# A change to a kernel

A Trainium2 kernel in raw Bass. Each change is traced through the code before it is run; then its result is given, and at the end why.

## The inputs

From the reference program:

~~~python
D_MODEL = 1024
BATCH = 1
SEQ = 1024
DEPTH = 1
N_MLA_HEADS = 4
MLA_NOPE_DIM = 64
MLA_ROPE_DIM = 32
MLA_QK_DIM = MLA_NOPE_DIM + MLA_ROPE_DIM
MLA_V_DIM = 64
MLA_Q_RANK = 384
MLA_KV_RANK = 256
MLA_WIDTH = N_MLA_HEADS * MLA_V_DIM
N_FOX_HEADS = 4
FOX_HEAD_DIM = 64
FOX_WIDTH = N_FOX_HEADS * FOX_HEAD_DIM
FOX_FORGET_BIAS_INIT = 3.0
S5_GROUPS = 16
S5_GROUP_CH = 16
S5_STATE = 64
S5_WIDTH = S5_GROUPS * S5_GROUP_CH
N_BRANCHES = 3
BRANCH_WIDTH = 256
D_FF = 2816
CONV_WIDTH = 3
Q_BLOCK = 128
ROPE_THETA = 10000.0
NORM_EPS = 1e-6
NEG_INF = -1e30
IN_WIDTHS = (MLA_Q_RANK, MLA_KV_RANK, MLA_ROPE_DIM,
             FOX_WIDTH, FOX_WIDTH, FOX_WIDTH, N_FOX_HEADS,
             S5_WIDTH, N_BRANCHES * D_MODEL)
D_IN = sum(IN_WIDTHS)
kernel_name = "hybrid_mla_fox_s5_gated_trunk"
~~~

The reference program's inputs, by name, type and shape:

~~~text
x: float32 [1, 1024, 1024]
positions: int32 [1, 1024]
attn_norm_g: float32 [1, 1024]
w_in: float32 [1, 1024, 4772]
q_lat_norm_g: float32 [1, 384]
w_uq: float32 [1, 384, 4, 96]
kv_lat_norm_g: float32 [1, 256]
w_ukv: float32 [1, 256, 4, 128]
mla_q_norm_g: float32 [1, 96]
mla_k_norm_g: float32 [1, 96]
fox_q_norm_g: float32 [1, 64]
fox_k_norm_g: float32 [1, 64]
fox_f_bias: float32 [1, 4]
s5_lambda_re: float32 [1, 16, 64]
s5_lambda_im: float32 [1, 16, 64]
s5_b_re: float32 [1, 16, 64, 16]
s5_b_im: float32 [1, 16, 64, 16]
s5_c_re: float32 [1, 16, 16, 64]
s5_c_im: float32 [1, 16, 16, 64]
s5_d: float32 [1, 16, 16]
s5_log_step: float32 [1, 16]
s5_w_glu: float32 [1, 256, 256]
s5_b_glu: float32 [1, 256]
w_branch: float32 [1, 3, 256, 1024]
w_out: float32 [1, 1024, 1024]
ffn_norm_g: float32 [1, 1024]
w_up: float32 [1, 1024, 5632]
ffn_conv_w: float32 [1, 3, 5632]
w_down: float32 [1, 2816, 1024]
~~~

## The kernel

This version passes the check below. Parts that the changes do not touch are left out, as marked.

~~~python
from contextlib import ExitStack
import math
import numpy as np
import concourse.bass as bass
from concourse import mybir
F32 = mybir.dt.float32
F32R = mybir.dt.float32r
BF16 = mybir.dt.bfloat16
I32 = mybir.dt.int32
ALU = mybir.AluOpType
ACT = mybir.ActivationFunctionType
AX = mybir.AxisListType
P = 128
T, D, KD = 1024, 1024, 8
TT = T // P
BANK = 512
Q_RANK, KV_RANK = 384, 256
H, NOPE, ROPE = 4, 64, 32
QK = NOPE + ROPE
VD = 64
FH, FD = 4, 64
GR, GC, ST = 16, 16, 64
# ... lines 23 to 27 left out
KR = FD + 2 * FH + 2
# ... lines 29 to 32 left out
C_U = C_F + FH
# ... lines 34 to 52 left out
        self.gpsimd, self.sync, self.done, self.glu_scalar = gpsimd, sync, done, glu_scalar
# ... lines 54 to 61 left out
def setup(nc, ctx, ins):
# ... lines 63 to 86 left out
    m.ident = m.sb("ident", [P, P])
# ... lines 88 to 98 left out
    m.ps = ctx.enter_context(nc.psum_tensor("ps", [P, 8, BANK], F32))
    m.h_hi = cols(m.R, 0, KD, T)
    m.h_lo = cols(m.R, KD * T, KD, T)
    m.dve_step, m.pool_step = (Chain(ctx.enter_context(nc.semaphore(n))) for n in ("dve_step", "pool_step"))
# ... lines 103 to 105 left out
    m.scr_act = nc.dram_tensor("scr_act", (FF // P, P, T), F32, kind="Internal").ap()
    m.scr_lat = nc.dram_tensor("scr_lat", (P, TT * 672), F32, kind="Internal").ap()
    return m
def f32(ap):
    return ap.bitcast(F32)
class NormAndTurn:
    def __init__(self, m, tag, gain, squares_to, scaled_to):
        self.m, self.gain, self.squares_to, self.scaled_to = m, gain, squares_to, scaled_to
        self.rows = cols(m.F, 0, TT, D)
        self.sq_done, self.ms_done, self.rstd_done, self.scaled, self.turned, self.hi_done, self.done = (
            m.sem(f"{tag}_{n}") for n in ("sq", "ms", "rstd", "scaled", "turned", "hi", "lo"))
        self.ssq, self.rstd, self.expo = m.stat[:, 0:TT], m.stat[:, 8:8 + TT], m.stat[:, 16:16 + TT]
    def square(self, act, i):
        self.m.nc.scalar.activation(self.squares_to(i), self.rows[:, i, :], ACT.Square,
                                    accum_out=self.ssq[:, i:i + 1]).then_inc(self.sq_done, 1)
        act.wait_ge(self.sq_done, i + 1)
    def mean(self, dve, i):
        dve.wait_ge(self.sq_done, i + 1)
        self.m.nc.vector.tensor_scalar(self.ssq[:, i:i + 1], self.ssq[:, i:i + 1], 1.0 / D, EPS, ALU.mult, ALU.add).then_inc(self.ms_done, 1)
# ... lines 125 to 131 left out
    def scale(self, dve, i):
        dve.wait_ge(self.rstd_done, i + 1)
        self.m.nc.vector.tensor_scalar(self.scaled_to[:, i, :], self.rows[:, i, :], self.rstd[:, i:i + 1], None, ALU.mult).then_inc(self.scaled, 1)
    def keep_busy(self, n):
# ... lines 136 to 172 stand in the diff
    vec_in, row_in, vec_turned, vec_done, const = (m.sem(n) for n in ("vec_in", "row_in", "vec_turned", "vec_done", "const"))
    nrm = NormAndTurn(m, "attn", m.g_attn, lambda i: cols(m.R, 31744, D), cols(m.F, 0, TT, D))
    x_in = [m.sem(f"x_in{i}") for i in range(TT)]
    chunks = [(0, 420), (C_U, GR * GC)]
    PAIR = (420, 932)
    NW, PW, UW = 420, BANK, GR * GC
    ROW = 448
    HALF = KD // 2
# ... lines 181 to 184 left out
    RAW_AT = (13600, 15648, 11552)
    raw = [cols(m.F, at, HALF, NW) for at in RAW_AT[:2]]
    raw_u = [cols(m.F, at, HALF, UW) for at in RAW_AT[:2]]
    quarter = [cols(m.F, at, HALF, PW) for at in RAW_AT]
    W0 = 2 * KD * T
    S_AT = (W0, W0 + 2 * HALF * BANK)
    B_AT = (S_AT[1] + 2 * HALF * BANK, S_AT[1] + 2 * HALF * BANK + 2 * HALF * PW)
    s_hi, s_lo = ([cols(m.R, at + e * HALF * BANK, HALF, BANK) for at in S_AT] for e in range(2))
    s_sum = [cols(m.plain_in_r(f"pair_sum{i}", at + HALF * BANK, HALF * BANK), 0, HALF, BANK) for i, at in enumerate(S_AT)]
    spare = cols(m.F, 17696, 2, BANK)
    lat_junk = m.vecs[:, P:3 * P].bitcast(BF16)
    b_hi, b_lo = ([cols(m.R, at + e * HALF * PW, HALF, PW) for at in B_AT] for e in range(2))
# ... lines 197 to 203 stand in the diff
    lat_ssq, lat_expo, lat_rstd = m.stat[:, 24:40], m.stat[:, 40:56], m.statb[:, 0:2 * TT]
# ... lines 205 to 214 stand in the diff
        return a[:, HALF * inner:HALF * inner + HALF, BANK * tokens:BANK * tokens + BANK]
    PAIR_A = {1: [part(a, 0, 0) for a in (m.h_hi, m.h_lo)], 2: [part(a, 0, 1) for a in (m.h_hi, m.h_lo)],
              4: [part(a, 1, 1) for a in (m.h_hi, m.h_lo)]}
# ... lines 218 to 221 left out
    def b_split(n):
        return FIRST_SPLITS + n + 1
    def mm_of(j, t=3):
        return 4 * JOBS.index(j) + t + 1
# ... lines 226 to 239 left out
    def copied(n):
        return sum(len(pieces(i // TT, i % TT)) for i in range(n % 2, n + 1, 2))
# ... lines 242 to 254 left out
    scaled = m.fox_scaled = m.sem("fox_scaled")
    m.fox_bias = m.sem("fox_bias")
    m.fox_gain = [m.colv[:, 155 + i:156 + i] for i in range(2)]
# ... lines 258 to 267 stand in the diff
            sp.dma_start(m.scr_lat[:, cut], m.lat[:, 4 * half:4 * half + 4, :].rearrange("p a b -> p (a b)")).then_inc(m.lat_out, 16)
# ... lines 269 to 281 stand in the diff
            n = v.shape[1]
            sp.dma_start(m.rowg[:, at:at + n], v[0].partition_broadcast(P)).then_inc(row_in, 16)
            at += n
        for i, v in enumerate((m.ins["fox_q_norm_g"], m.ins["fox_k_norm_g"])):
# ... lines 286 to 292 stand in the diff
        load_quarter(1, 1, 2)
        sp.wait_ge(w_lo_done, b_split(1))
        load_quarter(0, 1, 1)
# ... lines 296 to 305 stand in the diff
        m.gate_fill.load(sp)
        sp.wait_ge(out_act, copied(tiles - 2))
        sp.wait_ge(out_dve, copied(tiles - 1))
        sp.dma_start(m.scr_u.rearrange("(t p) c -> p t c", p=P), m.u).then_inc(m.u_out, 16)
    def fox_power(pool, n):
        t = FOX_ORDER[n]
        at = slice(t * ndim, (t + 1) * ndim)
        pool.wait_ge(ms_done, n + 1)
        nc.gpsimd.tensor_tensor(rstd[:, at], ssq[:, at], flat(half_power)[:, 0:ndim], ALU.pow).then_inc(rstd_done, 1)
    def gpsimd(pool):
        m.pool_step.on(pool)
        m.pool_step(nc.gpsimd.memset(m.ident[:], 0.0))
# ... lines 318 to 347 left out
    def tensor(pe):
# ... lines 349 to 351 left out
        for j in range(CONV):
            nc.tensor.transpose(m.ps[:, 5, j * P:j * P + 44], m.vecs[0:44, j * P:(j + 1) * P], m.ident[0:44, 0:44])
        nc.tensor.transpose(m.ps[:, 5, 3 * P:3 * P + 67], m.vecs[0:67, 0:P], m.ident[0:67, 0:67]).then_inc(vec_turned, 1)
        def product(c, t, k, bank):
            width = chunks[c][1]
            hi, lo = (a[:, k, t * P:(t + 1) * P] for a in (m.h_hi, m.h_lo))
            wh, wl = w_hi[c % 2][:, k, 0:width], w_lo[c % 2][:, k, 0:width]
            o = m.ps[:, bank, 0:width]
            nc.tensor.matmul(o, hi, wh, start=(k == 0), stop=False)
            nc.tensor.matmul(o, hi, wl, start=False, stop=False)
            mm = nc.tensor.matmul(o, lo, wh, start=False, stop=(k == KD - 1))
# ... lines 363 to 385 stand in the diff
                pe.wait_ge(sum_lo, SUM_LO[j])
            hi, lo = PAIR_A[j]
            wh, wl = b_hi[1 - n % 2], b_lo[1 - n % 2]
            for t in range(4):
                if j == 2:
                    pe.wait_ge(out_act if t % 2 == 0 else out_dve, copied(4 + t))
# ... lines 392 to 395 left out
                o, cut, opens = m.ps[:, PAIR_BANK[j] + t, 0:PW], slice(t * P, (t + 1) * P), j in (1, 2, 7, 3)
                for k in range(HALF):
# ... lines 398 to 400 left out
                mm.then_inc(pair_mm, 1)
        for t in range(TT):
# ... lines 403 to 405 left out
            else:
                pe.wait_ge(out_act if n % 2 == 0 else out_dve, copied(n - 4))
            for k in range(KD):
                if t == 0 and k % HALF == 0:
                    pe.wait_ge(w_lo_done, b_split(6) + 1 + k // HALF)
# ... lines 411 to 416 left out
        pe.wait_ge(out_act, copied(LAST + 4))
        pe.wait_ge(out_dve, copied(LAST + 5))
    def scalar(act):
# ... lines 420 to 422 left out
        at = 44
        for v in (m.ins["attn_norm_g"], m.ins["ffn_norm_g"], m.ins["q_lat_norm_g"], m.ins["kv_lat_norm_g"], m.ins["s5_b_glu"]):
# ... lines 425 to 442 stand in the diff
                act.wait_ge(pair_mm, mm_of(JOBS[n - 2]))
            nc.scalar.activation(b_hi[1 - n % 2], quarter[RAW_OF[n]], ACT.Copy).then_inc(w_hi_done, 1)
        def sum_high(z, made, after, parts):
            act.wait_ge(sums_made, made)
            act.wait_ge(*after)
            for to, src in parts:
                nc.scalar.activation(to, src, ACT.Copy).then_inc(sum_hi, 1)
        def copy_block(j, tokens, half):
            for t in range(4):
                act.wait_ge(pair_mm, mm_of(j, t))
                for to, first, width in pair_pieces(half, 4 * tokens + t):
                    nc.scalar.activation(to, m.ps[:, PAIR_BANK[j] + t, first:first + width], ACT.Copy).then_inc(pair_copied, 1)
                yield
# ... lines 456 to 462 stand in the diff
            for i, (a, b) in enumerate(lat_parts):
# ... lines 464 to 468 left out
        def fox_square(n):
            t = FOX_ORDER[n]
            act.wait_ge(pair_added, adds((t // 4, 1), t % 4))
# ... lines 472 to 499 stand in the diff
            next(p1), next(p1), next(p1)
# ... lines 501 to 510 left out
            sum_high(0, 3, (pair_mm, mm_of(7)), ((s_hi[0][:, 0:2], spare),))
# ... lines 512 to 517 left out
            sum_high(1, 5, (pair_mm, mm_of(6)), ((s_hi[1], s_sum[1]),))
            p5 = copy_block(5, 0, 1)
            for t in range(4):
# ... lines 521 to 527 stand in the diff
            act.wait_ge(z_done, 1)
# ... lines 529 to 535 stand in the diff
                    nc.scalar.activation(to, m.ps[:, 4 + n % 4, first:first + width], ACT.Copy).then_inc(out_act, 1)
# ... lines 537 to 540 left out
            if n == TT - 1:
                pair()
    def vector(dve):
        step = m.dve_step.on(dve)
        V = nc.vector
# ... lines 546 to 583 left out
        def fox_scale(n):
            t = FOX_ORDER[n]
            dve.wait_ge(rstd_done, n + 1)
            if n == 0:
# ... lines 588 to 598 stand in the diff
        def b_sum(n, to, x, y, op):
            if n:
                dve.wait_ge(b_sums, n)
# ... lines 602 to 608 stand in the diff
                ins = V.tensor_tensor(to, to, a21[1][:, cut], ALU.subtract)
# ... lines 610 to 619 left out
        def third_sum(cut, to):
            step(V.tensor_tensor(to, a21[0][:, cut], a22[0][:, cut], ALU.add))
            step(V.tensor_tensor(to, to, a21[1][:, cut], ALU.add))
            V.tensor_tensor(to, to, a22[1][:, cut], ALU.add).then_inc(sums_made, 1)
        def fourth_sum():
            z = s_sum[1]
            dve.wait_ge(pair_mm, mm_of(6))
# ... lines 627 to 633 left out
        def add_block(j, tokens, half, t, after):
            dve.wait_ge(pair_mm, mm_of(j, t))
            dve.wait_ge(pair_copied, copies(after, t))
            for to, first, width in pair_pieces(half, 4 * tokens + t):
                V.tensor_tensor(to, m.ps[:, PAIR_BANK[j] + t, first:first + width], to, ALU.add).then_inc(pair_added, 1)
# ... lines 639 to 650 left out
        def pair():
            low, high, whole = slice(0, 2), slice(2, 4), slice(0, 4)
# ... lines 653 to 660 left out
            sum_low(1, 3, whole, s_sum[1])
# ... lines 662 to 668 stand in the diff
            lat_scales(0)
            split_b(4)
            dve.wait_ge(pair_mm, mm_of(7))
# ... lines 672 to 677 left out
            sum_low(1, 6, whole, s_sum[1])
# ... lines 679 to 685 stand in the diff
            lat_scales(1)
# ... lines 687 to 693 left out
            forget_logs()
# ... lines 695 to 741 stand in the diff
            if n in SUMS_AT:
# ... lines 743 to 747 left out
            if n % 2 == 1:
                dve.wait_ge(prod, n + 1)
                for to, first, width in pieces(n // TT, n % TT):
                    nc.vector.tensor_copy(to, m.ps[:, 4 + n % 4, first:first + width]).then_inc(out_dve, 1)
            if n == TT - 1:
                pair()
            if n == LAST + 5:
# ... lines 755 to 761 stand in the diff
        self.m = m
        self.banks = [banks[i % len(banks)] for units, banks in plan for i in range(2 * units)]
        self.count = len(self.banks) // 2
        at = 2 * KD * T
        self.raw, self.stage = cols(m.F, 17920, KD, P), cols(m.F, 17408, BANK)
        at += 12 * T
        self.w_hi = [cols(m.R, at + 2 * i * T, KD, P) for i in range(2)]
        self.w_lo = [cols(m.R, at + (2 * i + 1) * T, KD, P) for i in range(2)]
        self.w_in, self.hi, self.lo, self.half_mm, self.out, self.stored = (
            m.lasting_sem(f"gate_{n}") for n in ("w_in", "hi", "lo", "mm", "out", "stored"))
        self.at = {"pe": 0, "act": 0}
        self.copied = self.split = self.loaded = self.saved = 0
        self.w_src = m.ins["w_in"][0].rearrange("(k p) n -> p k n", p=P)
    def load(self, sp):
        u, self.loaded = self.loaded, self.loaded + 1
        if u < self.count:
# ... lines 778 to 780 left out
            sp.dma_start(self.raw, self.w_src[:, :, C_G + n * D + d * P:C_G + n * D + (d + 1) * P]).then_inc(self.w_in, 16)
# ... lines 782 to 793 left out
    def tensor(self, pe, n):
        m, nc = self.m, self.m.nc
        for i in range(self.at["pe"], self.at["pe"] + n):
# ... lines 797 to 805 left out
            src = (m.h_hi, m.h_lo, m.h_hi)[which]
# ... lines 807 to 865 left out
    hi = slice(VD * (h % 2), VD * (h % 2) + VD)
    lo = slice(VD - VD * (h % 2), 2 * VD - VD * (h % 2))
    return vv[h][:, :, hi], vv[h][:, :, lo]
class Attention:
    def __init__(self, m, tag, kd, q_of, k_of, vv, q_t, k_t, p_buf, pt, osum, branch, ready, fill, table, gain=None, v_ready=None, numbers=None, rows_ready=None, later=None):
        self.m, self.kd, self.q_of, self.k_of, self.vv, self.q_t, self.k_t = m, kd, q_of, k_of, vv, q_t, k_t
        self.p_buf, self.pt, self.osum, self.branch, self.ready, self.fill = p_buf, pt, osum, branch, ready, fill
        self.opening, self.table, self.gain, self.v_ready = OPENING[branch], table, gain, v_ready
# ... lines 874 to 881 left out
        self.S = [m.ps[:, 2 * i:2 * i + 2, :].rearrange("p b n -> p (b n)") for i in range(2)]
        fills = [(w, 0, 0) for w in "qk"]
# ... lines 884 to 886 left out
        self.fills = fills
        self.upto = {f[:2]: n + 1 for n, f in enumerate(fills)}
        self.at = {f: n for n, f in enumerate(fills)}
# ... lines 890 to 912 left out
    def turn(self, pe, f):
        nc, m, x = self.m.nc, self.m, self.fills[f]
        if f >= 2:
            pe.wait_ge(self.lo, f - 1)
        bank = m.ps[:, 4 + f % 2, :]
        if x[0] == "p":
            _, s, a, n = x
            for j in range(n):
                tr = nc.tensor.transpose(bank[:, j * P:(j + 1) * P], self.p_buf[s % 2][:, (a + j) * P:(a + j + 1) * P], m.ident[:])
        else:
            what, h, half = x
            if h == 0:
                self.ready(pe, what, half)
            elif self.rows_ready:
                self.rows_ready(pe, what, h)
            src = self.q_of if what == "q" else self.k_of
            for j in range(4):
                tr = nc.tensor.transpose(bank[0:self.kd, j * P:(j + 1) * P], src(h, 4 * half + j), m.ident[:])
        tr.then_inc(self.turned, 1)
# ... lines 932 to 938 left out
        S = self.S[s % 2]
# ... lines 940 to 947 left out
    def values(self, pe, n):
# ... lines 949 to 956 left out
        first, second = self.kept_at(2 * p), self.kept_at(2 * p + 1)
        o = m.ps[:, 6, (p % 2) * 2 * P:(p % 2 + 1) * 2 * P].rearrange("p (t q) -> p t q", q=P)
        last = 2 * p + 1
        for j in range(last + 1):
            tiles, to = (slice(first, second + 1, second - first), o) if j < last else (slice(second, second + 1), o[:, 1:2, :])
# ... lines 962 to 1000 left out
    def place(self, f):
# ... lines 1002 to 1006 left out
        what, h, half = x
        to = self.q_t if what == "q" else self.k_t
        return [t[0:self.kd, half * BANK:(half + 1) * BANK] for t in to], self.m.ps[0:self.kd, 4 + f % 2, :]
    def split_hi(self, act, f):
# ... lines 1011 to 1019 left out
        (hi, _), src = self.place(f)
        gain = self.gain["qk".index(x[0])] if self.gain and x[0] in "qk" else 1.0
        self.m.nc.scalar.activation(hi, src, ACT.Copy, scale=gain).then_inc(self.hi, 1)
    def exponent(self, act, s):
# ... lines 1024 to 1030 left out
        self.m.nc.scalar.activation(self.p_buf[b][:, 0:keys], self.S[b][:, 0:keys], ACT.Exp, bias=self.nmax[:, b:b + 1],
                                    scale=1.0 if self.mask_of(s) is None else -1.0, accum_out=self.rsum[:, b:b + 1]).then_inc(self.exped, 1)
    def out_rows(self, g):
        h, half = divmod(g, 2)
# ... lines 1035 to 1038 left out
        h, half, main, other = self.out_rows(g)
# ... lines 1040 to 1044 left out
        h, half, _, _ = self.out_rows(g)
# ... lines 1046 to 1087 left out
        S, least, mask = self.S[b][:, 0:keys], self.nmax[:, b:b + 1], self.mask_of(s)
# ... lines 1089 to 1095 left out
        V = self.m.nc.vector
# ... lines 1097 to 1101 left out
        (hi, lo), src = self.place(f)
        dve.wait_ge(self.hi, f + 1)
        what = self.fills[f][0]
        if self.gain and what in "qk":
# ... lines 1106 to 1110 left out
        h, half, main, _ = self.out_rows(g)
# ... lines 1112 to 1115 left out
        h, half, _, _ = self.out_rows(g)
# ... lines 1117 to 1120 left out
    def vector(self, dve, between=lambda dve: None, second=lambda what: None):
# ... lines 1122 to 1127 left out
        for s in range(ATT_STEPS + 1):
            h, i = divmod(s, TT)
            last = h + 1 >= H
# ... lines 1131 to 1155 left out
class PairedScores(Attention):
# ... lines 1157 to 1162 left out
    def turn(self, pe, f):
        nc, m, x = self.m.nc, self.m, self.fills[f]
        if f >= 2:
            pe.wait_ge(self.lo, f - 1)
        bank = m.ps[:, 4 + f % 2, :]
        if x[0] == "p":
            _, s, a, n = x
            for j in range(n):
                tr = nc.tensor.transpose(bank[:, j * P:(j + 1) * P], self.p_buf[s % 2][:, (a + j) * P:(a + j + 1) * P], m.ident[:])
        else:
            what, h, half = x
            if h == 0:
                self.ready(pe, what, half)
            rows, first = (KR, 0) if what == "q" else (FD, FH)
            for j in range(4):
                tr = nc.tensor.transpose(bank[0:rows, j * P:(j + 1) * P], m.aug[:, 4 * half + j, first + h, 0:rows], m.ident[:])
        tr.then_inc(self.turned, 1)
# ... lines 1180 to 1189 left out
        keys, at = (i + 1) * P, slice(i * P, (i + 1) * P)
        S = self.S[s % 2]
# ... lines 1192 to 1199 left out
    def place(self, f):
# ... lines 1201 to 1203 left out
        cut, bank = slice(x[2] * BANK, (x[2] + 1) * BANK), self.m.ps[:, 4 + f % 2, :]
# ... lines 1205 to 1209 left out
    def split_hi(self, act, f):
# ... lines 1211 to 1217 left out
        (hi, _), src = self.place(f)
        gain = self.gain_of(f, KR if x[0] == "q" else FD)
        self.m.nc.scalar.activation(hi, src, ACT.Copy, scale=gain).then_inc(self.hi, 1)
# ... lines 1221 to 1230 left out
        (hi, lo), src = self.place(f)
# ... lines 1232 to 1235 left out
        cut = slice(half * BANK, (half + 1) * BANK)
# ... lines 1237 to 1291 left out
        cut = slice(half * BANK, (half + 1) * BANK)
# ... lines 1293 to 1321 left out
    V = nc.vector
# ... lines 1323 to 1325 left out
        step(V.scalar_tensor_tensor(out=ang, in0=turns, scalar=-part, in1=ang, op0=ALU.mult, op1=ALU.add))
    step(V.tensor_scalar(ang, ang, PI32, -PI32, ALU.min, ALU.max))
    step(V.scalar_tensor_tensor(out=absang, in0=ang, scalar=-1.0, in1=ang, op0=ALU.mult, op1=ALU.min))
    return V.tensor_scalar(absang, absang, math.pi / 2, None, ALU.add)
def stage_mla(m, proj, fox, fox_att):
# ... lines 1331 to 1338 left out
    w_lo = [cols(m.split_in_f(f"mla_w_lo{i}", at, r * n), 0, r, n) for i, (at, r, n) in enumerate(((15360, 3, H * QK), (16512, 1, 512), (6608, 1, 512)))]
    w_hi = [cols(m.R, W0 + 10 * T, 3, H * QK)] + [cols(m.R, W0 + at, 1, H * 2 * NOPE) for at in (7 * T, 7 * T + 512)]
# ... lines 1341 to 1362 left out
    lat_in, w_in, pos_in, const, pos_t, ms_done, rstd_done, ang_done, rope_done, w_hi_done, w_lo_done, filled, lat_hi_done, lat_lo_done, q_prod, kv_prod, q_out, kv_out, k_out, v_hi, prep = (
# ... lines 1364 to 1367 left out
    gain = [m.colv[0:QK, 157 + i:158 + i] for i in range(2)]
# ... lines 1369 to 1379 left out
    def scale(which, h, half, V=nc.vector, step=m.dve_step):
        a, g = ((k, gk), (q, gq))[which]
        if half is None:
            x, r = a[:, :, h, :].rearrange("p (f t) d -> p f t d", f=2), rstd[:, :, which, :, h].unsqueeze(3).to_broadcast([P, 2, PAIRS, QK])
            tiles = slice(0, TT)
        else:
            tiles = slice(PAIRS * half, PAIRS * (half + 1))
            x, r = a[:, tiles, h, :], rstd[:, half, which, :, h].unsqueeze(2).to_broadcast([P, PAIRS, QK])
        step(V.tensor_tensor(x, x, r, ALU.mult))
        x = a[:, tiles, h, NOPE:QK]
        step(V.tensor_tensor(x, x, g[:, NOPE:QK].unsqueeze(1).to_broadcast([P, x.shape[1], ROPE]), ALU.mult))
    def rope(which, h, tiles, sn, cs, tmp, V=nc.vector, step=m.dve_step):
# ... lines 1392 to 1415 left out
        for h, which, turned in LATER[s]:
# ... lines 1417 to 1552 left out
    def tensor(pe):
# ... lines 1554 to 1571 left out
        def product(o, r, w, row, t, first, last):
            cut = slice(t * P, (t + 1) * P)
            for n, (x, y) in enumerate(((lat_hi[:, r, cut], w_hi[w]), (lat_hi[:, r, cut], w_lo[w]), (lat_lo[r][:, cut], w_hi[w]))):
                mm = nc.tensor.matmul(o, x, y[:, row, :], start=(first and n == 0), stop=(last and n == 2))
            return mm
# ... lines 1577 to 1600 left out
        V = nc.vector
# ... lines 1602 to 1675 left out
def s5(m, past, mla_att):
# ... lines 1677 to 1699 left out
    at = [16640]
# ... lines 1701 to 1719 left out
    ps = m.ps
# ... lines 1721 to 1725 left out
        first = 8 * (bank % 2) + bank // 2
# ... lines 1727 to 1823 left out
    def tensor(pe, between):
        I = m.ident
# ... lines 1826 to 1854 left out
        for j in range(J):
            for i, mat in enumerate((m_re, m_im)):
                for g2, r in enumerate(HALF_ROWS):
                    bank, cut = bank_of(2 * j + g2)
# ... lines 1859 to 1873 left out
        for g in range(GR):
            bank, cut = bank_of(g)
            nc.tensor.matmul(ps[:, 4 + bank, cut], u_t[:, g, :], toep[:, g, :], start=(cut.start == 0), stop=False, skip_group_check=True)
        pe.wait_ge(s["s_rdy"], 1)
        for j in range(J):
            for i, mat in enumerate((m_re, m_im)):
                for g2, r in enumerate(HALF_ROWS):
                    bank, cut = bank_of(2 * j + g2)
# ... lines 1882 to 1905 left out
        V = nc.vector
# ... lines 1907 to 2042 left out
class UpProjection:
# ... lines 2044 to 2046 left out
    HK = KD // 2
    PAIRS = FF // P
    def __init__(self, m):
        self.m = m
        HK, HT = self.HK, BANK
# ... lines 2052 to 2058 left out
        self.raw = [cols(m.F, 16896, 2, 2, HK, P), cols(m.plain_in_r("up_raw1", 28672, 2 * T), 0, 2, 2, HK, P)]
# ... lines 2060 to 2064 left out
        self.hi = {j: m.sem(f"up_w{j}_hi") for j in range(1, 8)}
        self.lo = {j: m.sem(f"up_w{j}_lo") for j in range(1, 8)}
# ... lines 2067 to 2073 left out
        self.src = m.ins["w_up"][0].rearrange("(h k p) n -> p h k n", p=P, h=2)
# ... lines 2075 to 2085 left out
        raw = self.raw[i % 2]
# ... lines 2087 to 2121 left out
        at = 44 * j + g * self.PAIRS + i
# ... lines 2123 to 2140 left out
        V, raw = self.m.nc.vector, self.raw[i % 2]
# ... lines 2142 to 2145 left out
        V.scalar_tensor_tensor(out=self.s[0], in0=raw[:, 1, 0], scalar=-1.0, in1=raw[:, 1, 1], op0=ALU.mult, op1=ALU.subtract).then_inc(self.s_done[1], 1)
        dve.wait_ge(self.s_done[1], i + 1)
        V.scalar_tensor_tensor(out=self.s[1], in0=self.s[0], scalar=-1.0, in1=raw[:, 0, 0], op0=ALU.mult, op1=ALU.subtract).then_inc(self.s_done[2], 1)
    def weight_sums_second(self, dve, i):
        V, raw = self.m.nc.vector, self.raw[i % 2]
# ... lines 2151 to 2174 left out
        V = self.m.nc.vector
        dve.wait_ge((self.scaled_g, self.scaled_v)[g], i + 1)
        V.scalar_tensor_tensor(out=c[:, 1:], in0=up[:, 0:T - 1], scalar=self.tap(1, g, i), in1=c[:, 1:], op0=ALU.mult, op1=ALU.add).then_inc(self.mid, 1)
        self.mids += 1
        dve.wait_ge(self.mid, self.mids)
        V.scalar_tensor_tensor(out=c[:, 2:], in0=up[:, 0:T - 2], scalar=self.tap(0, g, i), in1=c[:, 2:], op0=ALU.mult,
                               op1=ALU.add).then_inc((self.conv_g, self.conv_v)[g], 1)
# ... lines 2182 to 2187 left out
    def product(self, pe, j, i, parts=range(HK)):
        nc = self.m.nc
        if parts[0] == 0:
            pe.wait_ge(self.lo[j], i + 1)
            if j in (1, 2, 7) and i >= 2:
                pe.wait_ge({1: self.c12, 2: self.c11, 7: self.c21}[j], i - 1)
            if j in (3, 4, 5, 6):
                pe.wait_ge({3: self.u4_out, 4: self.p7_out, 5: self.u2_out, 6: self.p1_out}[j], i + 1)
        o = self.bank(self.SUMS[j], i)
        for k in parts:
            for n, (w, h) in enumerate(((0, 0), (0, 1), (1, 0))):
                mm = nc.tensor.matmul(o, self.w[j][w][:, k, :], self.h[j][k][h], start=(j in self.OPENS and k == 0 and n == 0),
                                      stop=(k == self.HK - 1 and n == 2), skip_group_check=True)
        if parts[-1] == self.HK - 1:
            mm.then_inc(self.mm[j], 1)
class DownProjection:
    ORDER = (2, 1, 7, 6, 4, 5, 3)
    HF = FF // P // 2
# ... lines 2206 to 2212 left out
    def __init__(self, m, up, row_trips):
# ... lines 2214 to 2217 left out
        H = self.HF * BANK
        self.at = {"a21": 0, "b12": H, "b22": 2 * H, "a11": 3 * H, "b11": 4 * H, "a22": 5 * H}
        self.slots = self.F0 + 8192
        self.x, self.c1, self.c2 = (cols(self.all, self.F0 + 1024 + i * 4 * BANK, 4, BANK) for i in range(3))
        self.x_in, self.res_in = row_trips[0], row_trips[2:2 + self.CHUNKS]
        self.slot_in = [m.sem(f"down_slot_in{i}") for i in range(self.SLOTS)]
        self.wide_in = [(row_trips[1], 16), (up.w_in[0], 16 * FF // P), (up.w_in[1], 16 * FF // P), (m.sem("down_wide_in"), 0)]
        self.hi, self.lo, self.mm, self.summed, self.copied, self.added, self.last, self.saved = (
            m.sem(f"down_{n}") for n in ("hi", "lo", "mm", "summed", "copied", "added", "last", "saved"))
        order = [x for n in range(self.STEPS) for x in self.sums_at(n)]
        self.made = {x: n + 1 for n, x in enumerate(order)}
    def sums_at(self, n):
        HF, C = self.HF, self.CHUNKS
        out = []
        for what, first, per, count in (("s3", 19, 2, C), ("t3", 20, 2, C), ("t2", 28, 2, C), ("s2", 29, 2, C), ("t4", 41, 1, HF),
                                        ("s1", 50, 2, C), ("t1", 51, 2, C), ("s4", 63, 1, HF)):
# ... lines 2234 to 2243 left out
        at = {x: y + k * BANK for x, y in self.at.items()}
# ... lines 2245 to 2266 left out
        to = self.all[:, self.slot(j, k):self.slot(j, k) + BANK]
# ... lines 2268 to 2271 left out
        src = self.m.scr_act[f][:, 0:BANK] if features else self.m.ins["w_down"][0, f * P:(f + 1) * P, 0:BANK]
# ... lines 2273 to 2279 left out
        to = [self.chunk(name, c)[:, 0:n * BANK].rearrange("p (f n) -> p f n", n=BANK) for name in ("a21", "b12")]
# ... lines 2281 to 2283 left out
        half, other = int(name[1 if name[0] == "b" else 2]) - 1, int(name[2 if name[0] == "b" else 1]) - 1
        f, n = half * self.HF + 2 * c, min(2, self.HF - 2 * c)
        cut = slice(other * BANK, (other + 1) * BANK)
# ... lines 2287 to 2312 left out
        to = self.m.ins["out"][0, r * BANK:(r + 1) * BANK, c * BANK:(c + 1) * BANK].rearrange("(t p) n -> p t n", p=P)
# ... lines 2314 to 2349 left out
    def sum(self, dve, what, c):
        V, Q = self.m.nc.vector, self.chunk
        last = min(2 * c + 1, self.HF - 1)
        if what == "s3":
            dve.wait_ge(self.res_in[c], 16 + 80)
            dve.wait_ge(self.lo, self.step_of(1, last) + 1)
            ins = V.tensor_tensor(Q("a11", c), Q("a11", c), Q("a21", c), ALU.subtract)
        elif what == "t3":
            dve.wait_ge(self.res_in[c], 16 + 80)
            ins = V.tensor_tensor(Q("b12", c), Q("b22", c), Q("b12", c), ALU.subtract)
# ... lines 2360 to 2451 left out
    nc, ps = m.nc, m.ps
# ... lines 2453 to 2460 left out
    raw = [cols(m.F, at, 2, P) for at in (8192, 8448, 17920)]
# ... lines 2462 to 2470 left out
    w_hi = [cols(m.R, at, 2, P) for at in w_at]
# ... lines 2472 to 2497 left out
    def split(act, it, u):
        if u >= UNITS:
            it, u = it + 1, u - UNITS
        after(act, w_in[u % DEEP], (it * (UNITS // DEEP) + u // DEEP + 1) * 16)
        after(act, proj_mm, it * UNITS + u - (DEEP - 1))
        nc.scalar.activation(w_hi[u % DEEP], raw[u % DEEP], ACT.Copy).then_inc(hi_done, 1)
# ... lines 2504 to 2683 left out
            def square(t):
                act.wait_ge(x_add, 2 * t + 2)
                if t == 0:
                    act.wait_ge(wo_lo_done, KD)
                A(junk, rows[:, t, :], ACT.Square, accum_out=ssq[:, t:t + 1]).then_inc(sq_done, 1)
                act.wait_ge(sq_done, t + 1)
# ... lines 2690 to 2838 left out
            def mean(t):
                dve.wait_ge(sq_done, t + 1)
                V.tensor_scalar(ssq[:, t:t + 1], ssq[:, t:t + 1], 1.0 / D, EPS, ALU.mult, ALU.add).then_inc(ms_done, 1)
            def scale(t):
                dve.wait_ge(rstd_done, t + 1)
                dve.wait_ge(row_trips[t], 16)
                if t in (0, 4):
                    dve.wait_ge(gain_in, 16 * (t // 4 + 1))
                r = rows[:, t, :].rearrange("p (k f) -> p k f", f=P)
                V.scalar_tensor_tensor(out=r, in0=r, scalar=rstd[:, t:t + 1], in1=gain_row[t // 4], op0=ALU.mult, op1=ALU.mult).then_inc(scaled, 1)
# ... lines 2849 to 3034 left out
            def turn(k, half, bank):
                for j in range(4):
                    tr = nc.tensor.transpose(ps[:, bank, j * P:(j + 1) * P], rows[:, 4 * half + j, k * P:(k + 1) * P], m.ident[:])
                return tr
# ... lines 3039 to 3128 left out
~~~

## The check

Each version is built for the chip and then run in the instruction-level simulator with its race detector on. The run must end, and the outputs must be finite and agree with the reference within bounds. A version can fail by a data race, a semaphore race, a deadlock, NaN or inf, wrong values, a read of memory that it has not written, or a refusal by the build. The simulator fills memory that was never written with NaN and refuses most reads of bytes that still belong to an earlier tile.

## Change 1, to the kernel above

~~~diff
--- before.py
+++ after.py
@@ -136,37 +136,53 @@
         wide = self.m.identb[:].unsqueeze(1).to_broadcast([P, 4, P])
         for _ in range(n):
             self.m.nc.tensor.matmul(self.m.ps[:, 6, :], self.m.identb[:], wide, start=True, stop=True, skip_group_check=True)
+    PAIR = 2 * P
     def turn_first(self, pe):
-        for j in range(4):
+        for j in range(2):
             self.keep_busy(BUSY[j])
             pe.wait_ge(self.scaled, j + 1)
-            for n in range(4):
-                t = self.m.nc.tensor.transpose(self.m.ps[:, n, j * P:(j + 1) * P], self.scaled_to[:, j, n * P:(n + 1) * P], self.m.ident[:])
-                if j == 3:
+            for k in range(KD):
+                at = (k % 2) * self.PAIR + j * P
+                t = self.m.nc.tensor.transpose(self.m.ps[:, k // 2, at:at + P], self.scaled_to[:, j, k * P:(k + 1) * P], self.m.ident[:])
+                if j == 1 and k % 2 == 1:
                     t.then_inc(self.turned, 1)
+    def turn_pair(self, pe, fills):
+        pe.wait_ge(self.scaled, 4)
+        for f in fills:
+            bank = f - 4
+            pe.wait_ge(self.done, 2 * bank + 2)
+            for i in range(2):
+                for j in range(2):
+                    at, k = i * self.PAIR + j * P, 2 * bank + i
+                    t = self.m.nc.tensor.transpose(self.m.ps[:, bank, at:at + P], self.scaled_to[:, 2 + j, k * P:(k + 1) * P], self.m.ident[:])
+            t.then_inc(self.turned, 1)
     def turn(self, pe, fills):
-        for n in fills:
-            half, k = divmod(n, KD)
+        for f in fills:
+            k = f - 8
             if k == 0:
-                pe.wait_ge(self.scaled, 4 * half + 4)
-            if n >= 4:
-                pe.wait_ge(self.done, n - 3)
+                pe.wait_ge(self.scaled, TT)
+            pe.wait_ge(self.done, KD + 2 * k + 2 if k < 4 else 2 * KD + k - 3)
             for j in range(4):
-                t = self.m.nc.tensor.transpose(self.m.ps[:, n % 4, j * P:(j + 1) * P],
-                                               self.scaled_to[:, 4 * half + j, k * P:(k + 1) * P], self.m.ident[:])
+                t = self.m.nc.tensor.transpose(self.m.ps[:, f % 4, j * P:(j + 1) * P],
+                                               self.scaled_to[:, 4 + j, k * P:(k + 1) * P], self.m.ident[:])
             t.then_inc(self.turned, 1)
-    def hi(self, act, fills):
-        for n in fills:
-            half, k = divmod(n, KD)
-            act.wait_ge(self.turned, n + 1)
-            self.m.nc.scalar.activation(self.m.h_hi[:, k, half * BANK:(half + 1) * BANK], self.m.ps[:, n % 4, :],
-                                        ACT.Copy, scale=self.gain[:, k:k + 1]).then_inc(self.hi_done, 1)
-    def lo(self, dve, fills):
-        for n in fills:
-            half, k = divmod(n, KD)
-            cut = slice(half * BANK, (half + 1) * BANK)
+    def split_of(self, n):
+        if n < 2 * KD:
+            pair, k = divmod(n, KD)
+            at = (k % 2) * self.PAIR
+            return 4 * pair + k // 2, k, slice(pair * self.PAIR, (pair + 1) * self.PAIR), self.m.ps[:, k // 2, at:at + self.PAIR]
+        k = n - 2 * KD
+        return 8 + k, k, slice(BANK, 2 * BANK), self.m.ps[:, k % 4, :]
+    def hi(self, act, splits):
+        for n in splits:
+            f, k, cut, src = self.split_of(n)
+            act.wait_ge(self.turned, f + 1)
+            self.m.nc.scalar.activation(self.m.h_hi[:, k, cut], src, ACT.Copy, scale=self.gain[:, k:k + 1]).then_inc(self.hi_done, 1)
+    def lo(self, dve, splits):
+        for n in splits:
+            f, k, cut, src = self.split_of(n)
             dve.wait_ge(self.hi_done, n + 1)
-            self.m.nc.vector.scalar_tensor_tensor(out=self.m.h_lo[:, k, cut], in0=self.m.ps[:, n % 4, :], scalar=self.gain[:, k:k + 1],
+            self.m.nc.vector.scalar_tensor_tensor(out=self.m.h_lo[:, k, cut], in0=src, scalar=self.gain[:, k:k + 1],
                                                   in1=f32(self.m.h_hi[:, k, cut]), op0=ALU.mult, op1=ALU.subtract).then_inc(self.done, 1)
 def stage_load_norm_project(m):
     nc = m.nc
@@ -197,7 +213,7 @@
     w_hi = [cols(m.R, W0, KD, ROW)[:, :, 0:NW], cols(m.R, S_AT[0], KD, UW)]
     w_lo = [cols(m.R, W0 + KD * ROW, KD, ROW)[:, :, 0:NW], cols(m.R, B_AT[0], KD, UW)]
     raw_in = [m.sem(f"pw_in{i}") for i in range(3)]
-    FIRST = ((0, 1), (1, 2), (2, 4))
+    FIRST = ((0, 1), (1, 2), (2, 4), (4, 6), (6, 8))
     first_in = [m.sem(f"pw_first_in{i}") for i in range(len(FIRST))]
     w_hi_done, w_lo_done, prod, out_act, out_dve = (m.sem(n) for n in ("pw_hi", "pw_lo", "p_prod", "p_act", "p_dve"))
     m.lat_out, m.u_out = m.sem("lat_out"), m.sem("u_out")
@@ -205,10 +221,9 @@
     lat_parts = ((0, Q_RANK), (Q_RANK, Q_RANK + KV_RANK))
     lat_sq, lat_ms, lat_rstd_done, lat_normed = (m.sem(f"p_lat_{n}") for n in ("sq", "ms", "rstd", "normed"))
     w_src = m.ins["w_in"][0].rearrange("(k p) n -> p k n", p=P)
-    EXTRA = len(FIRST) - 1
     JOBS = (1, 2, 7, 6, 4, 5, 3)
     RAW_OF = (0, 1, 1, 0, 1, 0, 2)
-    FIRST_SPLITS = len(FIRST) + 1
+    FIRST_SPLITS = len(FIRST)
     pair_mm, pair_copied, pair_added, b_sums, sums_made, sum_hi, sum_lo = (
         m.sem(f"pair_{n}") for n in ("mm", "copied", "added", "b_sums", "sums_made", "sum_hi", "sum_lo"))
     def part(a, tokens, inner):
@@ -258,10 +273,9 @@
     m.prod_all = lambda eng: eng.wait_ge(prod, tiles)
     m.gate_fill = GateFill(m, GATE_PLAN)
     def sync(sp):
-        def weights(c, half):
-            first, n = chunks[c]
-            to = (raw, raw_u)[c][half]
-            sp.dma_start(to, w_src[:, HALF * half:HALF * half + HALF, first:first + n]).then_inc(raw_in[half], 16)
+        def weights_u(half):
+            first, n = chunks[1]
+            sp.dma_start(raw_u[half], w_src[:, HALF * half:HALF * half + HALF, first:first + n]).then_inc(raw_in[half], 16)
         def store_lat(half):
             sp.wait_ge(lat_normed, TT * (half + 1))
             cut = slice(half * TT // 2 * 672, (half + 1) * TT // 2 * 672)
@@ -269,13 +283,13 @@
         def load_quarter(inner, half, place):
             first = PAIR[half]
             sp.dma_start(quarter[place], w_src[:, HALF * inner:HALF * inner + HALF, first:first + PW]).then_inc(raw_in[place], 16)
-        for i in range(4):
+        for i in range(2):
             sp.dma_start(nrm.rows[:, i, :], m.ins["x"][0, i * P:(i + 1) * P, :]).then_inc(x_in[i], 16)
         n = chunks[0][1]
         for (a, b), done in zip(FIRST, first_in):
-            sp.dma_start(raw[0][:, a:b, 0:n], w_src[:, a:b, 0:n]).then_inc(done, 16)
-        weights(0, 1)
-        for i in range(4, TT):
+            at = a % HALF
+            sp.dma_start(raw[a // HALF][:, at:at + b - a, 0:n], w_src[:, a:b, 0:n]).then_inc(done, 16)
+        for i in range(2, TT):
             sp.dma_start(nrm.rows[:, i, :], m.ins["x"][0, i * P:(i + 1) * P, :]).then_inc(x_in[i], 16)
         at = 0
         for v in (m.ins["mla_q_norm_g"], m.ins["mla_k_norm_g"], m.ins["fox_q_norm_g"], m.ins["fox_k_norm_g"], m.ins["fox_f_bias"]):
@@ -286,7 +300,7 @@
             sp.dma_start(m.colv[0:FD, 155 + i:156 + i], v[0].rearrange("(d o) -> d o", o=1)).then_inc(row_in, 16)
         for i, v in enumerate((m.ins["mla_q_norm_g"], m.ins["mla_k_norm_g"])):
             sp.dma_start(m.colv[0:NOPE, 157 + i:158 + i], v[0, 0:NOPE].rearrange("(d o) -> d o", o=1)).then_inc(row_in, 16)
-        sp.wait_ge(w_lo_done, len(FIRST))
+        sp.wait_ge(w_lo_done, 3)
         load_quarter(0, 0, 0)
         sp.wait_ge(w_lo_done, FIRST_SPLITS)
         load_quarter(1, 0, 1)
@@ -296,10 +310,10 @@
         sp.wait_ge(w_lo_done, b_split(2))
         load_quarter(1, 0, 1)
         sp.wait_ge(w_lo_done, b_split(4))
-        weights(1, 1)
+        weights_u(1)
         store_lat(0)
         sp.wait_ge(w_lo_done, b_split(5))
-        weights(1, 0)
+        weights_u(0)
         sp.wait_ge(w_lo_done, b_split(6))
         m.gate_fill.load(sp)
         store_lat(1)
@@ -363,23 +377,34 @@
             if k == KD - 1:
                 mm.then_inc(prod, 1)
         nrm.turn_first(pe)
-        nrm.keep_busy(BUSY[4])
-        for half in range(2):
-            if half:
-                nrm.turn(pe, range(KD + 4, 2 * KD))
-            for k in range(KD):
-                pe.wait_ge(nrm.done, half * KD + k + 1)
-                if half == 0:
-                    pe.wait_ge(w_lo_done, (1, 2, 3, 3)[k] if k < HALF else 2 + EXTRA)
-                    if k == 0:
-                        pe.wait_ge(vec_done, 2)
-                for j in range(4):
-                    t = 4 * half + j
-                    if half and k == 0:
-                        pe.wait_ge(out_act if t % 2 == 0 else out_dve, copied(t - 4))
-                    product(0, t, k, 4 + j)
-                if half == 0:
-                    nrm.turn(pe, [k + 4])
+        nrm.keep_busy(BUSY[2])
+        pe.wait_ge(vec_done, 2)
+        for k in range(KD):
+            pe.wait_ge(nrm.done, k + 1)
+            pe.wait_ge(w_lo_done, (1, 2, 3, 3, 4, 4, 5, 5)[k])
+            for t in range(2):
+                product(0, t, k, 4 + t)
+            if k == KD - 2:
+                nrm.turn_pair(pe, (4, 5))
+        nrm.turn_pair(pe, [6])
+        for k in range(KD):
+            pe.wait_ge(nrm.done, KD + k + 1)
+            for t in range(2, 4):
+                product(0, t, k, 4 + t)
+            if k == 1:
+                nrm.turn_pair(pe, [7])
+            if k >= 4:
+                nrm.turn(pe, [k + 4])
+        for k in range(KD):
+            pe.wait_ge(nrm.done, 2 * KD + k + 1)
+            for t in range(4, TT):
+                if k == 0:
+                    pe.wait_ge(out_act if t % 2 == 0 else out_dve, copied(t - 4))
+                product(0, t, k, t)
+                if k == 0 and t == 5:
+                    nrm.turn(pe, [12])
+            if k < 3:
+                nrm.turn(pe, [13 + k])
         for n, j in enumerate(JOBS):
             pe.wait_ge(w_lo_done, b_split(n))
             if j in SUM_LO:
@@ -425,18 +450,13 @@
             n = v.shape[1] // P
             act.dma_start(m.vecs[at:at + n, 0:P], v[0].rearrange("(r c) -> r c", c=P)).then_inc(vec_in, 16)
             at += n
-        def split(c, half):
-            if c == 0:
-                act.wait_ge(raw_in[1], 16)
-                src = raw[1]
-            else:
-                act.wait_ge(raw_in[half], (32, 80)[half])
-                act.wait_ge(pair_mm, mm_of(5))
-                src = raw_u[half]
-            nc.scalar.activation(w_hi[c][:, HALF * half:HALF * half + HALF, :], src, ACT.Copy).then_inc(w_hi_done, 1)
+        def split_u(half):
+            act.wait_ge(raw_in[half], (32, 64)[half])
+            act.wait_ge(pair_mm, mm_of(5))
+            nc.scalar.activation(w_hi[1][:, HALF * half:HALF * half + HALF, :], raw_u[half], ACT.Copy).then_inc(w_hi_done, 1)
         def split_b(n):
             if n in (0, 1, 6):
-                act.wait_ge(raw_in[RAW_OF[n]], {0: 16, 1: 32, 6: 16}[n])
+                act.wait_ge(raw_in[RAW_OF[n]], {0: 16, 1: 16, 6: 16}[n])
             else:
                 act.wait_ge(b_sums, n - 1)
             if n >= 2:
@@ -456,7 +476,8 @@
         def split_first(i):
             (a, b), n = FIRST[i], chunks[0][1]
             act.wait_ge(first_in[i], 16)
-            nc.scalar.activation(w_hi[0][:, a:b, 0:n], raw[0][:, a:b, 0:n], ACT.Copy).then_inc(w_hi_done, 1)
+            at = a % HALF
+            nc.scalar.activation(w_hi[0][:, a:b, 0:n], raw[a // HALF][:, at:at + b - a, 0:n], ACT.Copy).then_inc(w_hi_done, 1)
         def lat_squares(t):
             act.wait_ge((out_act, out_dve)[t % 2], copied(t))
             act.wait_ge(pair_added, adds((t // 4, 0), t % 4))
@@ -472,28 +493,29 @@
             if n >= 2:
                 act.wait_ge(ms_done, n - 1)
             nc.scalar.activation(sq[n % 2].rearrange("p g d -> p (g d)"), m.fqk[:, t, :], ACT.Square).then_inc(sq_done, 1)
-        for i in range(4):
+        def square(i):
             act.wait_ge(x_in[i], 16)
             nrm.square(act, i)
-        split_first(0)
+        square(0), square(1)
+        split_first(0), split_first(1), split_first(2)
         act.wait_ge(vec_done, 2)
-        split_first(1)
-        split_first(2)
-        nrm.hi(act, range(2))
-        split(0, 1)
-        nrm.hi(act, range(2, 4))
-        for i in (4, 5):
-            act.wait_ge(x_in[i], 16)
-            nrm.square(act, i)
-        for i in (6, 7):
-            nrm.hi(act, [i - 2])
-            act.wait_ge(x_in[i], 16)
-            nrm.square(act, i)
-        nrm.hi(act, [6])
+        nrm.hi(act, range(4))
+        split_first(3)
+        nrm.hi(act, range(4, 6))
+        square(2)
+        split_first(4)
+        square(3)
+        nrm.hi(act, range(6, 8))
+        square(4), square(5)
+        nrm.hi(act, range(8, 12))
+        square(6)
+        nrm.hi(act, range(12, 14))
+        square(7)
+        nrm.hi(act, range(14, 16))
         split_b(0)
-        nrm.hi(act, [7])
+        nrm.hi(act, range(16, 18))
         split_b(1)
-        nrm.hi(act, range(KD, KD + 4))
+        nrm.hi(act, range(18, 20))
         def pair():
             sum_high(0, 1, (prod, TT), ((s_hi[0][:, 0:2], spare), (s_hi[0][:, 2:4], s_sum[1][:, 2:4])))
             p1 = copy_block(1, 0, 0)
@@ -521,7 +543,7 @@
                 next(p5)
                 if t < 3:
                     lat_squares(4 + t)
-            split(1, 0), split(1, 1)
+            split_u(0), split_u(1)
             lat_squares(7)
             for n in range(4):
                 fox_square(n)
@@ -529,7 +551,7 @@
             nc.scalar.activation(e, ez, ACT.Exp).then_inc(e_done, 1)
         for n in range(tiles):
             if n == 4:
-                nrm.hi(act, range(KD + 4, 2 * KD))
+                nrm.hi(act, range(20, 24))
             if n % 2 == 0:
                 act.wait_ge(prod, n + 1)
                 for to, first, width in pieces(n // TT, n % TT):
@@ -588,11 +610,10 @@
                 dve.wait_ge(m.lat_out, 32)
             V.tensor_tensor(m.aug[:, t, :, 0:FD], m.fqk[:, t, :].rearrange("p (g d) -> p g d", d=FD),
                             rstd[:, t * ndim:(t + 1) * ndim].unsqueeze(2).to_broadcast([P, ndim, FD]), ALU.mult).then_inc(scaled, 1)
-        def split(c, half):
-            dve.wait_ge(w_hi_done, FIRST_SPLITS if c == 0 else b_split(6) + 1 + half)
-            src = raw[1] if c == 0 else raw_u[half]
+        def split_u(half):
+            dve.wait_ge(w_hi_done, b_split(6) + 1 + half)
             cut = slice(HALF * half, HALF * half + HALF)
-            V.tensor_tensor(w_lo[c][:, cut, :], src, f32(w_hi[c][:, cut, :]), ALU.subtract).then_inc(w_lo_done, 1)
+            V.tensor_tensor(w_lo[1][:, cut, :], raw_u[half], f32(w_hi[1][:, cut, :]), ALU.subtract).then_inc(w_lo_done, 1)
         def split_b(n):
             dve.wait_ge(w_hi_done, b_split(n))
             V.tensor_tensor(b_lo[1 - n % 2], quarter[RAW_OF[n]], f32(b_hi[1 - n % 2]), ALU.subtract).then_inc(w_lo_done, 1)
@@ -602,7 +623,7 @@
             V.tensor_tensor(quarter[to], quarter[x], quarter[y], op).then_inc(b_sums, 1)
         a11, a12, a21, a22 = ([f32(part(a, t, i)) for a in (m.h_hi, m.h_lo)] for t in range(2) for i in range(2))
         def first_sum():
-            dve.wait_ge(nrm.done, 2 * KD)
+            dve.wait_ge(nrm.done, 3 * KD)
             for cut, to in ((slice(0, 2), spare), (slice(2, 4), s_sum[1][:, 2:4])):
                 step(V.tensor_tensor(to, a11[0][:, cut], a21[0][:, cut], ALU.subtract))
                 step(V.tensor_tensor(to, to, a11[1][:, cut], ALU.add))
@@ -662,7 +683,7 @@
             for t in range(2, 4):
                 add_block(2, 0, 0, t, 1)
             split_b(3)
-            dve.wait_ge(raw_in[1], 64)
+            dve.wait_ge(raw_in[1], 48)
             b_sum(2, 1, 1, 0, ALU.subtract)
             b_sum(3, 0, 2, 0, ALU.subtract)
             lat_means(0)
@@ -679,7 +700,7 @@
             split_b(6)
             for t in range(3):
                 add_block(5, 1, 1, t, 5)
-            split(1, 0), split(1, 1)
+            split_u(0), split_u(1)
             add_block(5, 1, 1, 3, 5)
             lat_means(1)
             add_block(3, 0, 1, 0, 5)
@@ -695,47 +716,53 @@
         def split_first(i):
             (a, b), n = FIRST[i], chunks[0][1]
             dve.wait_ge(w_hi_done, i + 1)
-            nc.vector.tensor_tensor(w_lo[0][:, a:b, 0:n], raw[0][:, a:b, 0:n], f32(w_hi[0][:, a:b, 0:n]), ALU.subtract).then_inc(w_lo_done, 1)
-        def norms(first, last):
-            nrm.mean(dve, first)
-            for i in range(first, last):
-                if i + 1 < last:
-                    nrm.mean(dve, i + 1)
-                nrm.scale(dve, i)
+            at = a % HALF
+            nc.vector.tensor_tensor(w_lo[0][:, a:b, 0:n], raw[a // HALF][:, at:at + b - a, 0:n], f32(w_hi[0][:, a:b, 0:n]), ALU.subtract).then_inc(w_lo_done, 1)
         SUMS_AT = {LAST: (4,), LAST + 2: (5, 6), LAST + 4: (7,)}
         SCALES_AT = {LAST + 2: (0, 1), LAST + 4: (2, 3, 4), LAST + 6: (5, 6, 7)}
-        norms(0, 2)
+        nrm.mean(dve, 0)
+        nrm.mean(dve, 1)
+        nrm.scale(dve, 0)
         dve.wait_ge(vec_turned, 1)
         nc.vector.tensor_copy(m.conv_w, m.ps[:, 5, 0:3 * P].rearrange("p (j c) -> p j c", j=CONV)[:, :, 0:44]).then_inc(vec_done, 1)
         nc.vector.tensor_copy(m.colv[:, 132:155], m.ps[:, 5, 3 * P + 44:3 * P + 67]).then_inc(vec_done, 1)
+        nrm.scale(dve, 1)
+        dve.wait_ge(vec_done, 2)
+        for k in range(2):
+            split_first(k)
+            nrm.lo(dve, [k])
+        split_first(2)
+        nrm.lo(dve, range(2, 4))
+        split_first(3)
+        nrm.lo(dve, range(4, 6))
         nrm.mean(dve, 2)
+        split_first(4)
         nrm.mean(dve, 3)
         nrm.scale(dve, 2)
-        split_first(0)
+        nrm.lo(dve, [6])
         nrm.scale(dve, 3)
-        dve.wait_ge(vec_done, 2)
-        split_first(1)
-        nrm.lo(dve, range(2))
-        split_first(2)
-        split(0, 1)
-        nrm.lo(dve, range(2, 4))
-        norms(4, 6)
-        nrm.lo(dve, [4])
+        nrm.lo(dve, [7])
+        nrm.mean(dve, 4)
+        nrm.mean(dve, 5)
+        nrm.lo(dve, range(8, 10))
+        nrm.scale(dve, 4)
+        nrm.lo(dve, range(10, 12))
+        nrm.scale(dve, 5)
         nrm.mean(dve, 6)
-        nrm.lo(dve, [5])
+        nrm.lo(dve, range(12, 14))
         nrm.scale(dve, 6)
         nrm.mean(dve, 7)
-        nrm.lo(dve, [6])
+        nrm.lo(dve, range(14, 16))
         nrm.scale(dve, 7)
         split_b(0)
-        nrm.lo(dve, [7])
+        nrm.lo(dve, range(16, 18))
         split_b(1)
-        nrm.lo(dve, range(KD, KD + 4))
+        nrm.lo(dve, range(18, 20))
         for n in range(tiles):
             if n == 4:
-                nrm.lo(dve, range(KD + 4, 2 * KD))
+                nrm.lo(dve, range(20, 24))
                 first_sum()
-                dve.wait_ge(raw_in[1], 48)
+                dve.wait_ge(raw_in[1], 32)
                 dve.wait_ge(raw_in[2], 16)
                 b_sum(0, 1, 2, 1, ALU.subtract)
                 b_sum(1, 0, 1, 0, ALU.add)
@@ -755,7 +782,7 @@
                 forget_sums()
     m.fox_aug_ready = aug_ready
     return Programs(scalar, vector, tensor, gpsimd, sync)
-WARM, BUSY = 14, (0, 2, 5, 2, 5)
+WARM, BUSY = 14, (0, 2, 3)
 class GateFill:
     PER_HALF = 3 * KD
     def __init__(self, m, plan):
~~~

### Trace

1. Hunks in order.
- `NormAndTurn`: the PSUM fills are regrouped. Fills 0-3 hold token tiles 0,1 in banks 0-3 (two k per bank, `PAIR` = 256), fills 4-7 tiles 2,3, fills 8-15 tiles 4-7 in bank `f % 4`. `split_of` gives 24 splits. Semaphores `turned`, `hi_done`, `done`, `scaled`.
- `FIRST` has five pieces over `raw[0]`, `raw[1]`; `EXTRA` is removed; `FIRST_SPLITS` = 5.
- `sync`: `weights(0, 1)` is removed, so `raw_in[1]` loses 16. The load order of `x` changes, and the first wait is `w_lo_done` 3.
- `tensor`: three k-loops, product banks 4,5, then 6,7, then 4-7.
- `scalar`, `vector`: `split_u`, lowered `raw_in[1]` thresholds, a new opening order, `nrm.done` wait at `3 * KD`.
- `BUSY` has three entries.

2. Constants. The old `FIRST_SPLITS` was 3 + 1 = 4 and the new one is 5. Both engines now issue five first splits before `split_b(0)`, so `b_split(n)` = 6 + n names the right increment of `w_hi_done` and `w_lo_done`. The PE thresholds `(1, 2, 3, 3, 4, 4, 5, 5)[k]` match the pieces (0,1), (1,2), (2,4), (4,6), (6,8). For (4,6): `a // HALF` = 1, `at` = 0, so `raw[1][:, 0:2]`. For (6,8): `raw[1][:, 2:4]`. Together they fill what `weights(0, 1)` filled. `BUSY` is indexed at 0, 1, 2 only.

3. `raw_in[1]` counts. Old increments: `weights(0,1)` 16, first quarter into place 1 at 32, the next at 48, the one after `b_split(2)` at 64, `weights(1,1)` 80. New: 16, 32, 48, 64. The waits became 16 in `split_b(1)`, 32 before `b_sum(0)`, 48 before `b_sum(2)`, 64 in `split_u(1)`, each lowered by 16. `raw_in[0]` is untouched, and 16 and 32 stand. Can a wait for 16 be met by the second DMA? That DMA follows `sp.wait_ge(w_lo_done, b_split(1))`, which needs `split_b(1)` to have consumed the first. Each first piece has its own `first_in[i]`.

4. Overwrite of the raw areas. `quarter[0]` covers 13600-15648 in F and `raw[0]` 13600-15280. Its load waits `w_lo_done` 3, meaning pieces 0-2, all the readers of `raw[0]`; each DVE split waited for its ACT copy through `w_hi_done`. `quarter[1]` from 15648 waits for 5, after pieces 3 and 4 have read `raw[1]`. Both overwrites come after their last read.

5. Layout of the fills. `turn_first` writes tile j, block k at bank `k // 2`, column `(k % 2) * 256 + j * 128`. `split_of(3)` gives f = 1, k = 3, tokens 0:256, source `ps[:, 1, 256:512]`, which holds tile 0 then tile 1 of k = 3. `split_of(13)` gives pair 1, k = 5, f = 6, tokens 256:512, `ps[:, 2, 256:512]`; `turn_pair` with bank 2, i = 1 writes k = 5 for tiles 2,3 there. `split_of(23)` gives f = 15, k = 7, tokens 512:1024, bank 3, equal to `15 % 4`. Source and destination widths agree (256, 256, 512). `turned` rises in fill order: 1-4 in `turn_first` (on the last transpose of each bank), then fills 4, 5, 6, 7, 8-11, 12, 13-15, so `f + 1` names fill f. The Trainium skill, TensorE page, states that matmuls end in program order, which makes the increment on the last one sufficient.

6. Bank reuse by PE. Fill 4 (bank 0) waits `done` 2, the `lo` of splits 0,1; fill 7 (bank 3) waits 8. Fill 8 (k = 0) waits 8 + 2 = 10, splits 8,9; fill 11 waits 16. Fill 12 (k = 4) waits 16 + 4 − 3 = 17, split 16, the only reader of fill 8; fill 15 waits 20, split 19. Each `lo` waits for its `hi`, so PE never writes over an unread fill. Product banks: tile 4 starts in bank 4 after `copied(0)`, tile 7 in bank 7 after `copied(3)`. Bank 5 is first written after `pe.wait_ge(vec_done, 2)`. Bank 6 is used by `keep_busy` on the same engine earlier, and `start=(k == 0)` reopens it. `prod` still rises in tile order 0-7.

7. Does the wait chain close on itself? `hi(0)` needs `turned` 1, hence `scaled` 2, issued by DVE before `split_first(0)`. `turn_pair` needs `scaled` 4: DVE issues `scale(3)` after `lo(6)`, which needs `hi(6)` and fill 3 only. The first PE loop at k = 6 needs `done` 7 and `w_lo_done` 5, both issued earlier on DVE. Fill 7 comes at k = 1 of the second loop, needing `done` 10 and 8; `hi(14)` then unblocks. Fill 8 needs `scaled` 8: `scale(7)` follows `lo(15)`, which needs fill 7 and not fill 8; `square(7)` on ACT precedes `hi(14)`. `split_b(0)` needs the load gated by `w_lo_done` 3, already met. In the third loop k = 0 waits for `copied(0..3)`, issued at n = 0..3 after `hi(19)`/`lo(19)`, which need fill 11, issued in the second loop. `hi(20..23)` at n = 4 need fills 12-15, issued by k = 2. No cycle appears.

8. Two engines in one bank. Before the change each split owned a whole bank, so `lo(n)` on bank `n % 4` ran beside `hi(n + 1)` on another. Now splits 0 and 1 share bank 0: `ps[:, 0, 0:256]` and `ps[:, 0, 256:512]`, all 128 partitions. `hi(1)` waits only on `act.wait_ge(self.turned, f + 1)` with f = 0, the same value as `hi(0)`. `lo(0)` waits only on `dve.wait_ge(self.hi_done, n + 1)` = 1. ACT issues `nrm.hi(act, range(4))` with no wait on `done`. DVE's other waits before `lo(0)` are `vec_done` 2 and `w_hi_done` 1, both satisfied before `hi(0)`. So once `hi(0)` completes, DVE reads the low half of bank 0 while ACT reads the high half, with no semaphore between them. The same holds for the pairs (2,3), (4,5), (8,9), (10,11), (12,13), (14,15): `lo(2p)` against `hi(2p + 1)`. The Trainium skill, PSUM page, states that any two different engines on one bank and quadrant raise a collision, a ScalarE read against a VectorE read included, even at disjoint columns, and that the readers then get wrong data. No printed line orders `lo(0)` after `hi(1)`.

9. Remaining places. `first_sum` waits `done` 24, the last split. ACT's `sum_high(0, 1, (prod, TT), ...)` is unchanged. The bodies of the rstd step on GpSimd and of `SUM_LO` are left out; `mean` and `scale` still run in the order 0-7. New operands are fp32 PSUM reads, one PSUM input per DVE instruction, and no allocation grows.

10. Weighing. Counts, layouts, raw overwrites and the wait chain all close on quoted lines, so wrong values, a deadlock and a semaphore race are not expected. The one open fault is step 8: `hi(1)` on ACT and `lo(0)` on DVE read bank 0 with nothing ordering them, on every schedule, and it is met at the first split, before any later stage. The uncertainty is whether the race detector treats two reads at disjoint columns of one bank as a conflict; the check counts PSUM bank conflicts as races. The forecast is a data race on PSUM bank 0.

Verdict before the run: it fails with a data race (chance of passing: 33 in 100).

### Result

The version failed with a data race.

~~~text
PsumBankConflict: PSUM bank conflict (core 0): DVE READ(ps) and the earlier Activation READ(ps) both use PSUM bank 0, partitions 0-31, and nothing orders them: the earlier instruction is Activation instruction #13 and engine DVE is only synchronized with Activation instructions through #12.
Prior Instruction I-916 : ACT Activation wait:S[attn_turned]>=1 out=[dt.float32r@split_arena_set+1024:[[32768, 128], [1, 256]]] in=[dt.float32@ps_set+256:[[4096, 128], [1, 256]], 0, dt.float32@colv_set+133:[[160, 128], [1, 1]], 0] func=ActivationFunctionType.Copy  update:S[attn_hi]++1
Current Instruction I-3731 : DVE TensorScalarPtr wait:S[attn_hi]>=1 out=[dt.float32r@split_arena_set+8192:[[32768, 128], [1, 256]]] in=[dt.float32@ps_set:[[4096, 128], [1, 256]], dt.float32@colv_set+132:[[160, 128], [1, 1]], dt.float32@split_arena_set:[[32768, 128], [1, 256]]] op0=AluOpType.mult reverse0=False op1=AluOpType.subtract reverse1=False apply_transpose=False is_tensor_scalar_addr=False is_scalar_tensor_tensor=True is_tensor_tensor_scan=False negate_second_output=False  update:S[attn_lo]++1
~~~

## Trying a fix

Step 8 found it: Activation #13, reading ps at 256, is hi(1); the DVE read at ps offset 0 is lo(0), released by attn_hi 1. Every lower split of a pair must wait for both copies of its bank; waiting in lo needs no stall of ACT.

~~~diff
--- before.py
+++ after.py
@@ -182,5 +182,5 @@
         for n in splits:
             f, k, cut, src = self.split_of(n)
-            dve.wait_ge(self.hi_done, n + 1)
+            dve.wait_ge(self.hi_done, (n | 1) + 1 if n < 2 * KD else n + 1)
             self.m.nc.vector.scalar_tensor_tensor(out=self.m.h_lo[:, k, cut], in0=src, scalar=self.gain[:, k:k + 1],
                                                   in1=f32(self.m.h_hi[:, k, cut]), op0=ALU.mult, op1=ALU.subtract).then_inc(self.done, 1)
~~~

For splits 0-15, lo(2p) now waits for hi(2p + 1), so both ACT reads of a bank precede its DVE reads, and PE's existing waits on done cover both. The new risk is a cycle: lo(6) now needs hi(7), but that needs only fill 3 and square(3); lo(8), lo(10), lo(12) and lo(14) need the same fill as before. Splits 16-23 keep their waits. The remaining risk is a later fault hidden so far, likely in code left out. Chance of passing: 85 in 100.

The patched version passed the check.

The run confirms the wait in `lo`: all eight pairs pass (not run on a chip). It cures the fault and gives up only the overlap of `lo(2p)` with `hi(2p + 1)`; the two-k banks stay. "Must wait" is too strong: `hi(2p + 1)` waiting for `lo(2p)` would also order them. "Only fill 3 and square(3)" omits `split_first(4)` and ACT's earlier instructions. The forecast of a fault in left-out code was a guess.

## Why change 1 failed

The Trainium skill, "PSUM — Partial Sum Buffer", gives the rule: two engines may not use one bank and quadrant at once, even to read disjoint columns. Before the change the same two waits sufficed, because each split owned bank `n % 4` whole and PE refilled it only after `pe.wait_ge(self.done, n - 3)`. By that page overlapping reads on a chip raise the collision error, status 1004, and mostly return wrong data.

The trace in hindsight. Step 8 decided it. The two "other waits" it names before `lo(0)`, `vec_done` 2 and `w_hi_done` 1, are indeed met before `hi(0)`; it leaves out DVE's waits on `sq_done`, `rstd_done` and `vec_turned`, none of which orders `lo(0)` after `hi(1)`. Its pair list omits (6,7): ACT issues `nrm.hi(act, range(6, 8))` back to back, and `lo(6)` waited only for `hi_done` 7, so all eight pairs were exposed. The patched version covers all eight, since its wait applies to every n below `2 * KD`. The result settles the doubt of step 10: the detector counts two reads at disjoint columns of one bank as a conflict. Step 9 rested on left-out lines (the rstd step, `SUM_LO`), and steps 6 and 7 used `copied`, whose `pieces` is not printed. Step 9's "no allocation grows" does not hold for semaphores: `first_in` has one per entry of `FIRST` and goes from three to five, which had no part in the failure. Step 6's "Bank 5 is first written after `pe.wait_ge(vec_done, 2)`" holds only for the products: the transposes of `m.vecs` write bank 5 earlier, and that wait keeps the products off it until DVE has copied them out. The patched version passed, so no second fault showed.

To carry over. When a change packs two pieces into one PSUM bank, list which engines read or write each piece and check that semaphore waits, directly or through a chain, order the accesses of any two of TensorE, ScalarE and VectorE to the same bank and quadrant. Disjoint columns and read-only access do not make the overlap safe.
